# A change to a kernel

A Trainium2 kernel in raw Bass. Each change is traced through the code before it is run; then its result is given, and at the end why.

## The inputs

From the reference program:

~~~python
D_MODEL = 1024
BATCH = 1
SEQ = 256
DEPTH = 2
PL_DIM = 256
N_EVEN = (DEPTH + 1) // 2
N_ODD = DEPTH // 2
CONV_A_WIDTH = D_MODEL
CONV_A_KERNEL = 3
GDN_HEADS = 8
GDN_HEAD_DIM = 128
GDN_WIDTH = GDN_HEADS * GDN_HEAD_DIM
GDN_CONV_KERNEL = 4
GDN_CHUNK = 64
HGRN_HEAD_DIM = 128
HGRN_WIDTH = 2 * D_MODEL
HGRN_HEADS = HGRN_WIDTH // HGRN_HEAD_DIM
HGRN_CHUNK = 32
EVEN_IN = 4 * CONV_A_WIDTH + 4 * GDN_WIDTH + 2 * GDN_HEADS
EVEN_MIX = CONV_A_WIDTH + GDN_WIDTH
ODD_IN = 4 * HGRN_WIDTH
ODD_MIX = HGRN_WIDTH
DEEPNORM_ALPHA = (2.0 * DEPTH) ** 0.25
DEEPNORM_BETA = (8.0 * DEPTH) ** -0.25
NORM_EPS = 1e-5
DEPTH_2 = 1
N_MIXERS = 3
RMS_EPS = 1e-6
BLOCK = 128
NEG = -1e30
SWA_HEAD_DIM = 64
SWA_HEADS = D_MODEL // SWA_HEAD_DIM
SWA_KV_HEADS = SWA_HEADS // 8
SWA_GROUP = SWA_HEADS // SWA_KV_HEADS
WINDOW = 128
SB_HEAD_DIM = 64
SB_HEADS = D_MODEL // SB_HEAD_DIM
RET_QK_DIM = 256
RET_HEADS = D_MODEL // RET_QK_DIM
RET_V_DIM = 2 * RET_QK_DIM
D_FF = 4 * D_MODEL
def setup_inputs(seed=0):
    out = dict(first_inputs(seed))
    for name, value in second_inputs(seed + 1).items():
        if name != "x":
            out[name + "_2"] = value
    return out
def setup_inputs(seed=0):
    import zlib
    import numpy as np
    out = dict(_drawn_inputs(seed))
    spreads = {}
    factors = {'gdn_norm_g': 8.0,
     'lower_bounds': 8.0,
     'hgrn_norm_g': 8.0,
     'attn_norm_2': 6.432,
     'mlp_norm_2': 9.416,
     'final_norm_2': 8.113,
     'swa_sinks_2': 8.0}
    for name, (base, spread) in spreads.items():
        noise = np.random.default_rng([zlib.crc32(name.encode()), seed]).standard_normal(out[name].shape)
        drawn = base * np.exp(spread * noise) if base else spread * noise
        out[name] = __import__('jax').numpy.asarray(drawn.astype(out[name].dtype))
    for name, factor in factors.items():
        out[name] = (out[name] * factor).astype(out[name].dtype)
    return out
~~~

## The kernel

This version passes the check below. Parts that the changes do not touch are left out, as marked.

~~~python
from contextlib import ExitStack
import concourse.bass as bass
from concourse import mybir
F32 = mybir.dt.float32
F32R = mybir.dt.float32r
I32 = mybir.dt.int32
ALU = mybir.AluOpType
ACT = mybir.ActivationFunctionType
AX_X = mybir.AxisListType.X
P = 128
T = 256
NT = T // P
D = 1024
KT = D // P
COLS = 512
RAWK = 4
SPLK = 2
NRAW = 6
NSPL = 6
AHEAD = 5
GH = 8
HH = 16
AH = 16
AD = 64
ALPHA = 4.0 ** 0.25
EPS = 1e-5
RMS_EPS = 1e-6
LEVELS = [1, 2, 4, 8, 16, 32, 64]
STACK_A = 96
CONV_A, LB, LNG, LNB, ATTN, MLPN, GDNG, HGRNG, STACK_B = 0, 24, 56, 72, 88, 96, 104, 105, 106
C_ID, C_UPTO, C_AFTER, C_ONES = 0, P, 2 * P, 3 * P
# ... lines 32 to 34 left out
C_DIST = C_PICK + len(LEVELS) * P // 2
# ... lines 36 to 39 left out
GD_PARTS = ("gd_k", "gd_q", "gd_v", "gd_z")
GD_COLUMNS = {"gd_q": 0, "gd_k": 1, "gd_v": 2, "gd_z": 3}
HG_PARTS = ("hg_f", "hg_q", "hg_v", "hg_z")
HG_COLUMNS = {"hg_q": 0, "hg_f": 1, "hg_v": 2, "hg_z": 3}
SKEW = 10
# ... lines 45 to 48 left out
def load_list():
    def chunks(name, first, n):
        return [(name, first + i, 0, half) for i in range(n) for half in range(2)]
    def out_projection(name):
        first = [(name, c, 0, half) for c in range(2) for half in range(2)]
# ... lines 54 to 63 left out
LOADS = load_list()
SPLITS = 2 * len(LOADS)
FIRST_SPLIT = {}
UNITS_DONE = {}
for _n, (_name, _i, _g, _half) in enumerate(LOADS):
    FIRST_SPLIT.setdefault((_name, _i, _g), 2 * _n)
# ... lines 70 to 74 left out
for _i in range(HH // 2):
    UNITS_DONE[("qf", _i)] = UNITS_DONE[("hg_q", _i)]
    UNITS_DONE[("vz", _i)] = UNITS_DONE[("hg_z", _i)]
GROUPS = [("x_t", 0), ("x_t", 1)] + [(name, p) for p in range(GH // 2) for name in ("gd_kq", "gd_vz")] + [("hcbz", j) for j in range(KT)]
GROUPS += [("out_even", 0), ("out_even", 1)]
# ... lines 80 to 86 stand in the diff
    PAIR[_g] = _last if _g[0] == "score" and _g[1] > 0 else 1 - _last
    BEFORE[_g] = _used[PAIR[_g]]
    _used[PAIR[_g]] += 1
    _last = PAIR[_g]
TURNED = {g: i + 1 for i, g in enumerate(g for g in GROUPS if g not in UNITS_DONE)}
# ... lines 92 to 94 left out
GDN_AT = {GDN_FIRST[half] + n: (half, s) for half in range(2) for s, n in enumerate(GDN_BEHIND)}
Q_SPREAD = 128.0
PE_STEPS = [(s, g) for s in range(GSTEPS) for g in range(2) if (s, g) not in ((17, 1), (18, 0))]
DVE_STEPS = PE_STEPS
def pe_step(half, s, g):
# ... lines 100 to 105 stand in the diff
def build(nc, a, consts, out):
    with ExitStack() as ctx:
        def sem(name):
            return ctx.enter_context(nc.semaphore(name))
        def sb(name, shape, dt=F32, stack=ctx):
            return stack.enter_context(nc.sbuf_tensor(name, shape, dt))
        raw = sb("raw", [P, NRAW, SPLK * COLS])
        whi = sb("whi", [P, NSPL, SPLK * COLS], F32R)
        wlo = sb("wlo", [P, NSPL, SPLK * COLS], F32R)
        con = sb("con", [P, C_ALL])
        colA = sb("colA", [P, STACK_A])
        colB = sb("colB", [P, STACK_B])
        lbc = sb("lbc", [P, 7, HH])
        xtok = sb("xtok", [P, NT, D])
        x_hi = sb("x_hi", [P, KT, T], F32R)
        x_lo = sb("x_lo", [P, KT, T], F32R)
        ya_hi = sb("ya_hi", [P, KT, T], F32R)
        ya_lo = sb("ya_lo", [P, KT, T], F32R)
        with ExitStack() as ph:
# ... lines 125 to 131 stand in the diff
        ident = con[:, C_ID:C_ID + P]
        upto = con[:, C_UPTO:C_UPTO + P]
        after = con[:, C_AFTER:C_AFTER + P]
        ones = con[:, C_ONES:C_ONES + P]
# ... lines 136 to 138 left out
        ndist = con[:, C_DIST:C_DIST + 3 * P]
# ... lines 140 to 174 left out
        zt = sb("zt", [P, NT, D])
        gb = sb("gb", [P, 2, D])
        eg = sb("eg", [P, 2, COLS])
        xf = sb("xf", [P, 2, 2 * T])
        ptk = sb("ptk", [P, NT, T])
        p_hi = sb("p_hi", [P, NT, T], F32R)
        p_lo = sb("p_lo", [P, NT, T], F32R)
        stats = sb("stats", [P, NT, 2, 6])
        mv = sb("mv", [P, NT, 4])
        root = sb("root", [P, T])
        with ExitStack() as ph:
# ... lines 186 to 196 stand in the diff
            hi, lo, b = ((ya_hi, ya_lo, 0), (yb_hi, yb_lo, 8))[c // 2] if c < 4 else (ac_hi, ac_lo, 16)
            return hi[:, 4 * c - b:4 * c - b + 4, :], lo[:, 4 * c - b:4 * c - b + 4, :]
        DB = [[ctx.enter_context(nc.psum_tensor(f"dense{i}{j}", [P, 512], F32)) for j in range(2)] for i in range(2)]
        SB = [ctx.enter_context(nc.psum_tensor(f"bank{i}", [P, 512], F32)) for i in range(4)]
# ... lines 201 to 204 left out
        split_used = sem("split_used")
# ... lines 206 to 212 left out
        sinks_loaded = sem("sinks_loaded")
# ... lines 214 to 232 left out
        x_ready = sem("x_ready")
# ... lines 234 to 261 left out
        r_done = sem("r_done")
# ... lines 263 to 298 left out
        hg_hi = sem("hg_hi")
        hg_ready = sem("hg_ready")
        att_in = sem("att_in")
        att_neg = sem("att_neg")
# ... lines 303 to 308 stand in the diff
        att_hi = sem("att_hi")
        att_ready = sem("att_ready")
        relu_done = sem("relu_done")
        a_hi_done = sem("a_hi_done")
        a_ready = sem("a_ready")
        final_done = sem("final_done")
        vec_chain, act_chain = sem("vec_chain"), sem("act_chain")
        def pair_of(name, i):
            return DB[PAIR[(name, i)]]
        def unit_slot(u):
            return raw[:, u % NRAW, :]
        def weights(c, part):
            name, i, g, half = c
            k0 = (g * KT + half * RAWK + part * SPLK) * P
            def rows(w, n=SPLK):
# ... lines 324 to 326 left out
            if name in GD_COLUMNS:
                first = (4 + GD_COLUMNS[name]) * D + i * 2 * P
                return wide(a["w_in_even"][0][:, first:first + 2 * P])
            if name == "hcbz":
                return rows(a["w_in_even"][0][:, 0:4 * D]).rearrange("p k (s c) -> p k s c", s=4)[:, :, :, i * P:(i + 1) * P]
            if name in HG_COLUMNS:
                first = HG_COLUMNS[name] * 2 * D + i * 2 * P
                return wide(a["w_in_odd"][0][:, first:first + 2 * P])
            if name == "pl":
                return a["w_pl"][i][part * P:(part + 1) * P, :].rearrange("(k p) c -> p k c", p=P)
            tensor, layer, col = {"out_even": ("w_out_even", 0, i), "out_odd": ("w_out_odd", 0, i), "gate": ("w_pl_gate", i // 2, i % 2),
                                  "q_att": ("swa_w_qkv_2", 0, i), "o_att": ("swa_w_o_2", 0, i),
                                  "up": ("mlp_w_up_2", 0, i), "down": ("mlp_w_down_2", 0, i)}[name]
            w = a[tensor][layer]
            return rows(w[:, col * COLS:(col + 1) * COLS])
        ready_at = []
        total = [0] * NRAW
# ... lines 344 to 349 stand in the diff
            def load_x(c):
                cols = slice(c * COLS, (c + 1) * COLS)
                for i in range(NT):
                    sp.dma_start(xtok[:, i, cols], a["x"][0, i * P:(i + 1) * P, cols]).then_inc(x_loaded[c], 16)
            load_x(0)
            for u in range(SPLITS):
                c, part, slot = LOADS[u // 2], u % 2, u % NRAW
                if u == 1:
                    load_x(1)
                if u == NRAW:
                    for row, name in ((CONV_A, "conv_a_w"), (LB, "lower_bounds"), (LNG, "ln_g"), (LNB, "ln_b"), (ATTN, "attn_norm_2"),
                                      (MLPN, "mlp_norm_2"), (GDNG, "gdn_norm_g"), (HGRNG, "hgrn_norm_g")):
# ... lines 362 to 376 left out
                elif c[0] == "hcbz":
                    d, w = dst.rearrange("p (k s c) -> p k s c", k=SPLK, s=4), weights(c, part)
                    for k in range(SPLK):
                        sp.dma_start(d[:, k], w[:, k]).then_inc(raw_ready[slot], 16)
                else:
                    w = weights(c, part)
                    sp.dma_start(dst.rearrange("p (k c) -> p k c", k=w.shape[1]), w).then_inc(raw_ready[slot], 16)
            for i in range(NT):
                sp.wait_ge(final_done, 2 * i + 1)
                sp.dma_start(out[0, i * P:(i + 1) * P, 0:COLS], zt[:, i, 0:COLS]).then_inc(stored, 16)
        @block.gpsimd
# ... lines 388 to 397 stand in the diff
                    pool.wait_ge(split_used, u - NSPL + 1)
                slot, half = u % NSPL, SPLK * COLS // 2
                first = half if u < FIRST_SPLIT[("up", 0, 0)] else 0
                if first:
                    pool.tensor_tensor(wlo[:, slot, 0:half], unit_slot(u)[:, 0:half], whi[:, slot, 0:half].bitcast(F32), ALU.subtract)
                pool.tensor_tensor(wlo[:, slot, first:2 * half], unit_slot(u)[:, first:2 * half], whi[:, slot, first:2 * half].bitcast(F32),
                                   ALU.subtract).then_inc(lo_done, 1)
                beside = u - FIRST_SPLIT[("q_att", 1, 0)] - AHEAD
# ... lines 406 to 411 left out
        def _(pe):
            at = {"unit": 0}
# ... lines 414 to 440 left out
            def token_unit(name, i, q, xh, xl, start, stop):
                wh, wl = unit_ready()
                bank = pair_of(name, i)
                for kk in range(SPLK):
                    k = q * SPLK + kk
                    for t in range(NT):
                        tok = slice(t * P, (t + 1) * P)
# ... lines 448 to 450 left out
            def dense_feature(name, i, q, xh, xl):
                feature_unit(name, i, q, xh, xl).then_inc(split_used, 1)
            def transposes(name, first, src, source_ready, counts, halves=range(2)):
                for c in halves:
                    pe.wait_ge(source_ready, counts[c])
                    group_start(name, first + c)
                    bank = pair_of(name, first + c)
                    for b in range(2):
                        for j in range(2):
                            for t in range(NT):
                                k = 4 * c + 2 * b + j
                                last = pe.transpose(bank[b][:, j * T + t * P:j * T + (t + 1) * P], src[:, t, k * P:(k + 1) * P], ident)
                    last.then_inc(turned, 1)
            def token_half(u, bank, t, q, xh, xl, start, stop):
                wh, wl = unit_ready(u)
                tok = slice(t * P, (t + 1) * P)
                for kk in range(SPLK):
                    k = q * SPLK + kk
                    last = three(bank[:, :], (xh[:, k, tok], xl[:, k, tok]), (wh[:, kk, :], wl[:, kk, :]),
                                 start=start and kk == 0, stop=stop and kk == SPLK - 1)
                return last
# ... lines 472 to 484 left out
            def layer_tail(layer):
                first = at["unit"] - SKEW
# ... lines 487 to 502 left out
                for k in range(2):
                    wh, wl = unit_ready(first + 16 + k)
                    for t in range(NT):
                        tok = slice(t * P, (t + 1) * P)
# ... lines 507 to 564 left out
            def gd_dense(n):
                p, part, half = n // 8, GD_PARTS[n // 2 % 4], n % 2
# ... lines 567 to 584 left out
            def unit(g_buf, u):
# ... lines 586 to 588 left out
            def gdn(half, s):
                for g in range(2):
# ... lines 591 to 593 left out
                    tok = slice(g * P, (g + 1) * P)
# ... lines 595 to 698 left out
            def hg_dense(g):
                p, part, half = g // 8, HG_PARTS[g // 2 % 4], g % 2
# ... lines 701 to 708 left out
                if g == 1:
                    last.then_inc(split_used, 2)
                elif g != 2:
                    last.then_inc(split_used, 1)
            def hg_levels(p, k):
                par, s = p % 2, LEVELS[k - 1]
# ... lines 715 to 737 left out
            def hg_out(p):
                par = p % 2
# ... lines 740 to 784 left out
            for q in range(4):
                wh, wl = unit_ready()
                for kk in range(SPLK):
                    k = q * SPLK + kk
                    for t in range(2):
                        cols = slice(t * P, (t + 1) * P)
                        three(bank[0][:, t * T:(t + 1) * T], (wh[:, kk, cols], wl[:, kk, cols]), (x_hi[:, k, :], x_lo[:, k, :]),
                              start=(k == 0 and t == 0), stop=(k == KT - 1))
                        last = three(bank[1][:, t * P:(t + 1) * P], (x_hi[:, k, cols], x_lo[:, k, cols]),
                                     (wh[:, kk, 2 * P:3 * P], wl[:, kk, 2 * P:3 * P]), start=(k == 0 and t == 0), stop=(k == KT - 1))
                last.then_inc(split_used, 1)
            def o_unit(c, q):
                if q == 0:
# ... lines 798 to 803 stand in the diff
                    if t == 0:
                        pe.wait_ge(att_in, 4)
                    if t == 4:
                        pe.wait_ge(att_in, 6)
                    group_start("score", t)
                    bank = pair_of("score", t)
                    for j in range(2):
                        part = slice(j * AD, (j + 1) * AD)
                        pe.matmul(bank[j][:, 0:T], qa[part, t, P:T], ka[part, t // 4, :], start=True, stop=True)
                        last = pe.matmul(bank[j][:, T:T + P], qa[part, t, 0:P], ka[part, t // 4, 0:P], start=True, stop=True)
# ... lines 814 to 838 stand in the diff
                    for j in range(2):
                        part = slice(j * AD, (j + 1) * AD)
                        probs = pt[:, r % 2, :]
                        pe.matmul(SB[r % 2][part, 0:P], va[:, 0, v], probs[:, (4 + j) * P:(5 + j) * P], start=True, stop=True)
# ... lines 843 to 859 stand in the diff
            for g in range(4):
                for c in range(2):
                    if g == 0:
                        group_start("down", c)
                    for q in range(4):
# ... lines 865 to 868 left out
                        bank = pair_of("down", c)
                        for kk in range(SPLK):
                            for t in range(NT):
                                tok = slice(t * P, (t + 1) * P)
# ... lines 873 to 875 left out
                        last.then_inc(split_used, 1)
        @block.scalar
        def _(act):
            raised = {}
            at = {"unit": 0}
            def link(ins, sem_=act_chain):
                ins.then_inc(sem_, 1)
                settle(sem_)
            def settle(sem_):
                raised[id(sem_)] = raised.get(id(sem_), 0) + 1
                act.wait_ge(sem_, raised[id(sem_)])
# ... lines 887 to 890 left out
            def split_until(end):
                while at["unit"] < min(end, SPLITS):
                    u = at["unit"]
                    act.wait_ge(raw_ready[u % NRAW], ready_at[u])
                    if u >= NSPL:
                        act.wait_ge(split_used, u - NSPL + 1)
                        act.wait_ge(lo_done, u - NSPL + 1)
                    act.activation(whi[:, u % NSPL, :], unit_slot(u), ACT.Copy).then_inc(hi_done, 1)
                    at["unit"] += 1
            def group_ready(name, i):
                if (name, i) in UNITS_DONE:
                    act.wait_ge(split_used, UNITS_DONE[(name, i)])
                else:
                    act.wait_ge(turned, TURNED[(name, i)])
            def take_hi(src, hi, base, parts=range(4)):
                for b in parts:
                    act.wait_ge(xf_done, base + b + 1)
                    act.activation(hi[:, 2 * b:2 * b + 2, :], src[:, b % 2, :].rearrange("p (k t) -> p k t", k=2), ACT.Copy).then_inc(xhi_done, 1)
                    settle(xhi_done)
            def take_p(layer):
                act.wait_ge(p_t, layer + 1)
                act.activation(p_hi[:, :, :], SB[0][:, :].rearrange("p (k t) -> p k t", k=2), ACT.Copy).then_inc(p_hi_done, 1)
                settle(p_hi_done)
            def load_rows(layer):
                act.dma_start(ptk[:, :, :], a["p"][layer, 0].rearrange("(t p) c -> p t c", p=P)).then_inc(p_loaded, 16)
                act.dma_start(gb[:, 0, :], a["ln_g"][layer:layer + 1, :].broadcast_to([P, D])).then_inc(norm_rows, 16)
                act.dma_start(gb[:, 1, :], a["ln_b"][layer:layer + 1, :].broadcast_to([P, D])).then_inc(norm_rows, 16)
            def rstd(n, eps):
# ... lines 919 to 921 left out
                act.activation(mv[:, :, 2:3], mv[:, :, 2:3], ACT.Exp, scale=-0.5).then_inc(rstd_done, 1)
# ... lines 923 to 926 left out
            act.dma_start(gate_rows[:, 0, :], a["a_log"][0:1, :].broadcast_to([P, GH])).then_inc(rows_loaded, 16)
            act.dma_start(gate_rows[:, 1, :], a["dt_bias"][0:1, :].broadcast_to([P, GH])).then_inc(rows_loaded, 16)
# ... lines 929 to 934 left out
            act.activation(tail_hi[:, :, :], tail_w[:, :, :], ACT.Copy).then_inc(tail_split, 1)
            settle(tail_split)
            def gates():
                act.wait_ge(tail_turned, 1)
                act.activation(gt[:, 0:2, :, :].rearrange("p s t h -> p t s h"),
                    SB[1][:, T:T + 32].rearrange("p (t s h) -> p t s h", t=2, s=2), ACT.Copy).then_inc(tail_copied, 1)
# ... lines 941 to 944 left out
                act.activation(gate_rows[:, 0, :], gate_rows[:, 0, :], ACT.Exp).then_inc(gates_tanh, 1)
# ... lines 946 to 948 left out
                act.activation(gt[:, 4, :, :], gt[:, 4, :, :], ACT.Ln, bias=1.0).then_inc(gates_log, 1)
                settle(gates_log)
                tables(SILU_TABLES)
            PART = {"k": (0, GH, 0), "q": (1, 0, 1), "v": (2, 2 * GH, 0)}
            def conv_taps(p, part):
                si, col, b = PART[part]
# ... lines 955 to 986 left out
            def gdn(half, s):
                for g in range(2):
# ... lines 989 to 998 left out
                    if s == 18:
                        act.wait_ge(gdn_vector, dve_step(half, 17, 0))
                        hh = 4 * half + 2 * g
                        link(act.activation(B[:, :].rearrange("p (h t) -> p h t", h=2), qT[:, hh:hh + 2, :], ACT.Square,
                                            scale=(EPS * P * Q_SPREAD) ** 0.5))
# ... lines 1004 to 1113 left out
            def x2_high(layer, c, t):
                act.wait_ge(x2_turned, part_count(layer, c, t))
                bank, tok = pair_of(OUT[layer], c)[t], slice(t * P, (t + 1) * P)
# ... lines 1117 to 1124 left out
            def layer_end(layer):
                first = FIRST_SPLIT[(OUT[layer], 0, 0)]
# ... lines 1127 to 1152 left out
            def hg_forget(p):
# ... lines 1154 to 1158 left out
                for i in range(2):
                    h, cols = 2 * p + i, slice(i * T, (i + 1) * T)
                    act.activation(bank[:, cols], fth[:, cols], ACT.Identity, scale=lbc[:, 5, h:h + 1], bias=lbc[:, 4, h:h + 1]).then_inc(hg_decay, 1)
# ... lines 1162 to 1169 left out
            def hg_value(p):
# ... lines 1171 to 1173 left out
                act.activation(vtok[:, p % 2, :], pair_of("vz", p)[0][:, :], ACT.Copy).then_inc(hg_v, 1)
# ... lines 1175 to 1188 left out
            def hg_root(p):
# ... lines 1190 to 1192 left out
                act.activation(SB[3][:, :], SB[3][:, :], ACT.Exp, scale=-0.5).then_inc(hg_rs, 1)
                settle(hg_rs)
                tables(SILU_TABLES)
            def hg_high(p):
                act.wait_ge(hg_y, p + 1)
                hi = (ya_hi, yb_hi)[p // 4]
                act.activation(hi[:, 2 * (p % 4):2 * (p % 4) + 2, :], SB[3][:, :].rearrange("p (h t) -> p h t", h=2), ACT.Copy).then_inc(hg_hi, 1)
# ... lines 1200 to 1221 left out
            load_rows(1)
            layer_end(1)
            split_until(FIRST_SPLIT[("q_att", 0, 0)] + 1 + AHEAD)
            rstd(0, RMS_EPS)
# ... lines 1226 to 1258 stand in the diff
                bank = pair_of("up", c)
                for b in range(2):
                    act.wait_ge(relu_done, 2 * c + b + 1)
                    link(act.activation(bank[b][:, :], bank[b][:, :], ACT.Square))
                    act.activation(act_tiles(c)[0][:, 2 * b:2 * b + 2, :], bank[b][:, :].rearrange("p (k t) -> p k t", k=2), ACT.Copy).then_inc(a_hi_done, 1)
                    settle(a_hi_done)
            split_until(SPLITS)
            for i in range(NT):
                act.wait_ge(mean_done, 3 + i)
                link(act.activation(mv[:, i, 2:3], mv[:, i, 1:2], ACT.Ln, bias=RMS_EPS))
                act.activation(mv[:, i, 2:3], mv[:, i, 2:3], ACT.Exp, scale=-0.5).then_inc(rstd_done, 1)
                settle(rstd_done)
            act.wait_ge(final_done, 2)
            act.dma_start(out[0, 0:P, COLS:D], zt[:, 0, COLS:D]).then_inc(stored, 16)
            act.wait_ge(final_done, 4)
            act.dma_start(out[0, P:T, COLS:D], zt[:, 1, COLS:D]).then_inc(stored, 16)
            act.wait_ge(stored, 64)
        @block.vector
        def _(vec):
            raised = {}
            def link(ins, sem_=vec_chain):
                ins.then_inc(sem_, 1)
                settle(sem_)
            def settle(sem_):
                raised[id(sem_)] = raised.get(id(sem_), 0) + 1
                vec.wait_ge(sem_, raised[id(sem_)])
            def group_ready(name, i):
                if (name, i) in UNITS_DONE:
                    vec.wait_ge(split_used, UNITS_DONE[(name, i)])
                else:
                    vec.wait_ge(turned, TURNED[(name, i)])
            def free(name, i):
                vec.sem_inc(pair_free[PAIR[(name, i)]], 1)
            def take(name, first, src, hi, lo, base, gain=None, offset=None, parts=range(4)):
                def low(b):
                    vec.wait_ge(xhi_done, base + b + 1)
                    vec.tensor_tensor(lo[:, 2 * b:2 * b + 2, :], src[:, b % 2, :].rearrange("p (k t) -> p k t", k=2),
                        hi[:, 2 * b:2 * b + 2, :].bitcast(F32), ALU.subtract).then_inc(x_ready, 1)
                    settle(x_ready)
                for b in parts:
                    c, half = b // 2, b % 2
                    if half == 0:
                        group_ready(name, first + c)
                    bank = pair_of(name, first + c)[half]
                    if gain is None:
                        vec.tensor_copy(src[:, b % 2, :], bank[:, :]).then_inc(xf_done, 1)
                        settle(xf_done)
                    else:
                        for j in range(2):
                            k = 2 * b + j
                            o, i_ = src[:, b % 2, j * T:(j + 1) * T], bank[:, j * T:(j + 1) * T]
                            sig = xf_done if j else vec_chain
                            if offset is None:
                                link(vec.tensor_scalar(o, i_, colB[:, gain + k:gain + k + 1], None, ALU.mult), sig)
                            else:
                                link(vec.tensor_scalar(o, i_, colB[:, gain + k:gain + k + 1], colB[:, offset + k:offset + k + 1],
                                    ALU.mult, ALU.add), sig)
                    if half == 1:
                        free(name, first + c)
                    if b > parts[0]:
                        low(b - 1)
                low(parts[-1])
# ... lines 1321 to 1323 left out
            vec.tensor_tensor(tail_lo[:, :, :], tail_w[:, :, :], tail_hi[:, :, :].bitcast(F32), ALU.subtract).then_inc(tail_low, 1)
# ... lines 1325 to 1328 left out
            def gates():
# ... lines 1330 to 1339 left out
                vec.scalar_tensor_tensor(gt[:, 5, :, :], gt[:, 5, :, :], -1.0,
                    gate_rows[:, 0, :].unsqueeze(1).broadcast_to([P, NT, GH]), ALU.mult, ALU.mult).then_inc(gates_ready, 1)
# ... lines 1342 to 1389 left out
            def gdn(half, s):
                for g in range(2):
# ... lines 1392 to 1448 left out
                    elif s == 19:
# ... lines 1450 to 1453 left out
                        vec.scalar_tensor_tensor(o_gated[g].rearrange("p (h t) -> p h t", h=2), A[:, :].rearrange("p (h t) -> p h t", h=2),
                            colB[:, GDNG:GDNG + 1], szb[:, hh:hh + 2, :], ALU.mult, ALU.mult).then_inc(gdn_vector, 1)
# ... lines 1456 to 1460 left out
            def gdn_low(half):
                for g in range(2):
                    vec.wait_ge(gdn_hi, 2 * half + g + 1)
                    hh = 4 * half + 2 * g
                    vec.tensor_tensor(yb_lo[:, hh:hh + 2, :], VB[:, g, :].rearrange("p (h t) -> p h t", h=2),
                        yb_hi[:, hh:hh + 2, :].bitcast(F32), ALU.subtract).then_inc(gdn_ready, 1)
# ... lines 1467 to 1482 left out
            def ya_low(j):
                vec.wait_ge(ya_hi_done, j + 1)
                vec.tensor_tensor(ya_lo[:, j, :], pair_of("hcbz", j)[1][:, 0:T], ya_hi[:, j, :].bitcast(F32), ALU.subtract).then_inc(ya_ready, 1)
                settle(ya_ready)
                free("hcbz", j)
            for n in range(GD_STEPS):
# ... lines 1489 to 1492 left out
                if n == 12:
                    vec.wait_ge(stack_t, 2)
                    vec.tensor_copy(colB[:, :], SB[2][:, 0:STACK_B]).then_inc(cols_taken, 1)
# ... lines 1496 to 1523 left out
            def take_p(layer):
                vec.wait_ge(p_hi_done, layer + 1)
                vec.tensor_tensor(p_lo[:, :, :], SB[0][:, :].rearrange("p (k t) -> p k t", k=2), p_hi[:, :, :].bitcast(F32),
                    ALU.subtract).then_inc(p_ready, 1)
# ... lines 1528 to 1546 stand in the diff
                if squares:
                    link(vec.tensor_tensor(mv[:, :, 3:4], mv[:, :, 0:1], mv[:, :, 0:1], ALU.mult))
                    vec.tensor_tensor(mv[:, :, 1:2], mv[:, :, 1:2], mv[:, :, 3:4], ALU.add).then_inc(mean_done, 1)
                    settle(mean_done)
            def out_residual(layer, t):
                for c in range(2):
                    if t == 0:
                        vec.wait_ge(out_half, 2 * layer + c + 1)
                    else:
                        vec.wait_ge(split_used, FIRST_SPLIT[(OUT[layer], 0, 0)] + 14 + 2 * c)
                    bank, cols = pair_of(OUT[layer], c)[t], slice(c * COLS, (c + 1) * COLS)
                    link(vec.scalar_tensor_tensor(bank[:, :], xtok[:, t, cols], ALPHA, bank[:, :], ALU.mult, ALU.add))
# ... lines 1559 to 1570 left out
            def ln_low(layer, t):
                for c in range(2):
                    vec.wait_ge(ln_hi, part_count(layer, t, c))
                    four_, tok = slice(4 * c, 4 * c + 4), slice(t * P, (t + 1) * P)
                    vec.tensor_tensor(ya_lo[:, four_, tok], pair_of(OUT[layer], c)[t][:, :].rearrange("p (k t) -> p k t", k=4),
                        ya_hi[:, four_, tok].bitcast(F32), ALU.subtract).then_inc(ln_ready, 1)
                    settle(ln_ready)
            def gated(layer, c, t):
                n = 2 * c + t
                vec.wait_ge(gate_tanh, 4 * layer + n + 1)
                vec.wait_ge(split_used, FIRST_SPLIT[("pl", layer, 0)] + 2)
# ... lines 1582 to 1586 left out
            def x2_low(layer, c, t):
                vec.wait_ge(x2_hi, part_count(layer, c, t))
                bank, tok = pair_of(OUT[layer], c)[t], slice(t * P, (t + 1) * P)
# ... lines 1590 to 1639 left out
            def level(p, k):
                s, par = LEVELS[k - 1], p % 2
# ... lines 1642 to 1658 left out
            for g in range(HG_STEPS):
# ... lines 1660 to 1665 left out
                for p in range(HH // 2):
# ... lines 1667 to 1671 left out
                    if r == 14:
                        vec.wait_ge(hg_sq, p + 1)
                        vec.wait_ge(hg_z, p + 1)
                        vec.scalar_tensor_tensor(yg[:, :], SB[3][:, :], colB[:, HGRNG:HGRNG + 1], szo[:, p % 2, :], ALU.mult, ALU.mult).then_inc(hg_yg, 1)
# ... lines 1676 to 1680 left out
                    if r == 17:
# ... lines 1682 to 1684 left out
                        vec.tensor_tensor(lo[:, tiles, :], SB[3][:, :].rearrange("p (h t) -> p h t", h=2), hi[:, tiles, :].bitcast(F32),
                            ALU.subtract).then_inc(hg_ready, 1)
# ... lines 1687 to 1691 left out
            def queries(c):
                group_ready("q_att", c)
                bank = pair_of("q_att", c)
                for b in range(2):
                    vec.scalar_tensor_tensor(qa[:, 4 * c + 2 * b:4 * c + 2 * b + 2, :], bank[b][:, :].rearrange("p (k t) -> p k t", k=2),
                        AD ** -0.5, root[:, :].unsqueeze(1).broadcast_to([P, 2, T]), ALU.mult, ALU.mult).then_inc(att_in, 1)
                    settle(att_in)
                free("q_att", c)
# ... lines 1700 to 1702 left out
            group_ready("kv_att", 0)
            bank = pair_of("kv_att", 0)
            vec.tensor_tensor(ka[:, :, :], bank[0][:, :].rearrange("p (k t) -> p k t", k=2),
                root[:, :].unsqueeze(1).broadcast_to([P, 2, T]), ALU.mult).then_inc(att_in, 1)
            settle(att_in)
            link(vec.tensor_scalar(va[:, 0, :], bank[1][:, 0:P], mv[:, 0, 2:3], None, ALU.mult))
# ... lines 1709 to 1755 stand in the diff
                group_ready("up", c)
                bank = pair_of("up", c)
                for b in range(2):
                    tiles = bank[b][:, :].rearrange("p (k t) -> p k t", k=2)
                    vec.scalar_tensor_tensor(tiles, tiles, 0.0, root[:, :].unsqueeze(1).broadcast_to([P, 2, T]), ALU.max, ALU.mult).then_inc(relu_done, 1)
                    settle(relu_done)
                hi, lo = act_tiles(c)
                for b in range(2):
                    vec.wait_ge(a_hi_done, 2 * c + b + 1)
                    two = slice(2 * b, 2 * b + 2)
                    vec.tensor_tensor(lo[:, two, :], bank[b][:, :].rearrange("p (k t) -> p k t", k=2), hi[:, two, :].bitcast(F32),
                        ALU.subtract).then_inc(a_ready, 1)
                    settle(a_ready)
                free("up", c)
            for c in range(2):
                group_ready("down", c)
                for i in range(NT):
                    o = xtok[:, i, c * COLS:(c + 1) * COLS]
                    link(vec.tensor_tensor(o, o, pair_of("down", c)[i][:, :], ALU.add))
                    part_stats(c, i)
                    if c == 1:
                        link(vec.bn_aggr(mv[:, i, 0:2], stats[:, i, :, :].rearrange("p c s -> p (c s)")))
                        vec.scalar_tensor_tensor(mv[:, i, 1:2], mv[:, i, 0:1], mv[:, i, 0:1], mv[:, i, 1:2], ALU.mult, ALU.add).then_inc(mean_done, 1)
                        settle(mean_done)
            vec.wait_ge(norm_rows, 80)
            for i in range(NT):
                vec.wait_ge(rstd_done, 3 + i)
                for c in range(2):
                    cols = slice(c * COLS, (c + 1) * COLS)
                    vec.scalar_tensor_tensor(zt[:, i, cols], xtok[:, i, cols], mv[:, i, 2:3], gb[:, 0, cols], ALU.mult, ALU.mult).then_inc(final_done, 1)
# ... lines 1786 to 1826 left out
~~~

## The check

Each version is built for the chip and then run in the instruction-level simulator with its race detector on. The run must end, and the outputs must be finite and agree with the reference within bounds. A version can fail by a data race, a semaphore race, a deadlock, NaN or inf, wrong values, a read of memory that it has not written, or a refusal by the build. The simulator fills memory that was never written with NaN and refuses most reads of bytes that still belong to an earlier tile. The race detector takes semaphore waits and drains, with what follows from them, as order. Queue order serves between TensorE's matmuls and transposes, except in the row-tile case below; on another engine it does not order a compute instruction's write after an earlier compute instruction's read, whatever the distance. It also counts as data races, when nothing orders them, two engines on one PSUM bank and 32-partition quadrant, reads included; two matmuls from different row tiles of one tiling mode into one bank and quadrant; and two Pool instructions in which different Q7 cores both read or both write the same 16 partitions, the cores being counted from each operand's start partition. A wait on an engine's compute instruction covers its earlier compute instructions. Most reads of SBUF or PSUM bytes last written under another tensor's name are refused, padding included.

## Change 1, to the kernel above

~~~diff
--- before.py
+++ after.py
@@ -80,7 +80,7 @@
 GROUPS += [(name, p) for p in range(HH // 2) for name in ("qf", "vz")]
 GROUPS += [("out_odd", 0), ("out_odd", 1)]
 GROUPS += [("q_att", 0), ("kv_att", 0), ("q_att", 1)] + [("score", t) for t in range(8)]
-GROUPS += [("o_att", 0), ("o_att", 1), ("mlp_t", 0), ("mlp_t", 1)] + [("up", c) for c in range(8)] + [("down", 0), ("down", 1)]
+GROUPS += [("o_att", 0), ("o_att", 1)] + [("up", c) for c in range(8)] + [("down", 0), ("down", 1)]
 PAIR, BEFORE = {}, {}
 _used, _last = [0, 0], 1
 for _g in GROUPS:
@@ -100,6 +100,7 @@
     return half * len(PE_STEPS) + PE_STEPS.index((s, g)) + 1
 def dve_step(half, s, g):
     return half * len(DVE_STEPS) + DVE_STEPS.index((s, g)) + 1
+LG = 3 * P + 2
 OUT = ("out_even", "out_odd")
 def part_count(layer, first, second):
     return 4 * layer + 2 * first + second + 1
@@ -125,7 +126,7 @@
             qT = sb("qT", [P, GH, T], stack=ph)
             kT = sb("kT", [P, GH, T], stack=ph)
         with ExitStack() as ph:
-            lg = sb("lg", [P, 3, 6 * P], stack=ph)
+            lg = sb("lg", [P, 3, 2 * LG], stack=ph)
             pt = sb("pt", [P, 2, 6 * P], stack=ph)
         yb_hi = sb("yb_hi", [P, GH, T], F32R)
         yb_lo = sb("yb_lo", [P, GH, T], F32R)
@@ -186,11 +187,9 @@
             qa = sb("qa", [P, KT, T], stack=ph)
             ka = sb("ka", [P, 2, T], stack=ph)
             va = sb("va", [P, 2, P], stack=ph)
-            dg = sb("dg", [P, 2, 4 * P], stack=ph)
             rsum = sb("rsum", [P, 2, 4], stack=ph)
             sink_row = sb("sink_row", [P, AH], stack=ph)
-            nsink = sb("nsink", [P, AH], stack=ph)
-            st_att = sb("st_att", [P, 2, 4, 4], stack=ph)
+            st_att = sb("st_att", [P, 2, 2, 4], stack=ph)
         ac_hi = sb("ac_hi", [P, 16, T], F32R)
         ac_lo = sb("ac_lo", [P, 16, T], F32R)
         def act_tiles(c):
@@ -303,6 +302,12 @@
         att_exp = sem("att_exp")
         att_t = sem("att_t")
         att_pt = sem("att_pt")
+        att_pt_first = sem("att_pt_first")
+        att_sink = sem("att_sink")
+        o_half = sem("o_half")
+        mlp_turned = sem("mlp_turned")
+        mlp_hi = sem("mlp_hi")
+        mlp_ready = sem("mlp_ready")
         att_scale = sem("att_scale")
         att_root = sem("att_root")
         att_o = sem("att_o")
@@ -344,6 +349,8 @@
         for u in range(SPLITS):
             total[u % NRAW] += 16 * {"kv_att": 6, "hcbz": 2}.get(LOADS[u // 2][0], 1)
             ready_at.append(total[u % NRAW])
+        def score_block(t, head, b):
+            return lg[:, t % 3, LG * head + (P + 1) * b:LG * head + (P + 1) * b + P]
         block = ctx.enter_context(nc.Block())
         @block.sync
         def _(sp):
@@ -388,10 +395,11 @@
         def _(pool):
             def scales(t):
                 pool.wait_ge(att_root, t + 1)
-                if t - 1 > 0:
-                    pool.wait_ge(att_t, t - 1)
-                pool.tensor_tensor(dg[:, t % 2, :].rearrange("p (u c) -> p u c", u=4), ident.unsqueeze(1).broadcast_to([P, 4, P]),
-                                   rsum[:, t % 2, :].unsqueeze(2).broadcast_to([P, 4, P]), ALU.mult).then_inc(att_scale, 1)
+                rows = lg[:, t % 3, :].rearrange("p (h c) -> p h c", h=2)
+                for first, n, col in ((0, 2 * P + 1, 0), (2 * P + 2, P, 2)):
+                    o = rows[:, :, first:first + n]
+                    ins = pool.tensor_tensor(o, o, rsum[:, t % 2, col:col + 2].unsqueeze(2).broadcast_to([P, 2, n]), ALU.mult)
+                ins.then_inc(att_scale, 1)
             for u in range(SPLITS):
                 pool.wait_ge(hi_done, u + 1)
                 if u >= NSPL:
@@ -798,6 +806,13 @@
                     group_start("o_att", c)
                 pe.wait_ge(att_ready, 2 * q + 2)
                 token_unit("o_att", c, q, ya_hi, ya_lo, q == 0, q == 3).then_inc(split_used, 1)
+            def mlp_transposes(c, t):
+                pe.wait_ge(r_done, 2 * t + c + 1)
+                bank = pair_of("o_att", c)[t]
+                for j in range(4):
+                    k = 4 * c + j
+                    last = pe.transpose(bank[:, j * P:(j + 1) * P], xtok[:, t, k * P:(k + 1) * P], ident)
+                last.then_inc(mlp_turned, 1)
             dense_feature("q_att", 1, 0, x_hi, x_lo)
             for t in range(11):
                 if t < 8:
@@ -814,25 +829,23 @@
                     last.then_inc(turned, 1)
                 if t < 3:
                     dense_feature("q_att", 1, t + 1, x_hi, x_lo)
-                if t == 6:
-                    o_unit(0, 0)
-                if t in (8, 9):
-                    o_unit(t - 8, 9 - t)
+                if t in (6, 8, 9, 10):
+                    o_unit(t // 9, {6: 0, 8: 1, 9: 0, 10: 1}[t])
                 if 2 <= t < 10:
                     r = t - 2
-                    pe.wait_ge(att_exp, r + 1)
                     pe.wait_ge(att_scale, r + 1)
                     if r > 0:
                         pe.wait_ge(att_pt, r)
+                        pe.wait_ge(att_pt_first, r)
                     for j in range(6):
                         b = SB[2][:, j * P:(j + 1) * P] if j < 4 else SB[3][:, (j - 4) * P:(j - 3) * P]
-                        head, tile, block = (j // 2, 0, j % 2) if j < 4 else (j - 4, 1, 2)
-                        last = pe.matmul(b, lg[:, r % 3, (3 * head + block) * P:(3 * head + block + 1) * P],
-                                         dg[:, r % 2, (2 * tile + head) * P:(2 * tile + head + 1) * P], start=True, stop=True)
+                        head, block_ = (j // 2, j % 2) if j < 4 else (j - 4, 2)
+                        last = pe.transpose(b, score_block(r, head, block_), ident)
                     last.then_inc(att_t, 1)
                 if t >= 3:
                     r = t - 3
                     pe.wait_ge(att_pt, r + 1)
+                    pe.wait_ge(att_pt_first, r + 1)
                     if r - 1 > 0:
                         pe.wait_ge(att_ready, r - 1)
                     v = slice((r // 4) * AD, (r // 4 + 1) * AD)
@@ -843,17 +856,28 @@
                         pe.matmul(SB[r % 2][part, P:T], va[:, 0, v], probs[:, 2 * j * P:(2 * j + 1) * P], start=True, stop=False)
                         last = pe.matmul(SB[r % 2][part, P:T], va[:, 1, v], probs[:, (2 * j + 1) * P:(2 * j + 2) * P], start=False, stop=True)
                     last.then_inc(att_o, 1)
-            for c, q in ((1, 1), (0, 2), (0, 3), (1, 2), (1, 3)):
-                o_unit(c, q)
-                if (c, q) == (1, 2):
-                    transposes("mlp_t", 0, xtok, r_done, [2], range(1))
+            first = at["unit"]
+            at["unit"] += 4
+            for t, c, q in ((0, 0, 2), (0, 1, 2), (0, 0, 3), (0, 1, 3), (1, 0, 2), (1, 0, 3), (1, 1, 2), (1, 1, 3)):
+                pe.wait_ge(att_ready, 2 * q + 2)
+                last = token_half(first + 2 * c + q - 2, pair_of("o_att", c)[t], t, q, ya_hi, ya_lo, False, q == 3)
+                if t == 1:
+                    last.then_inc(split_used, 1)
+                elif q == 3:
+                    last.then_inc(o_half, 1)
+                if (t, c, q) == (1, 0, 2):
+                    mlp_transposes(0, 0)
+                if (t, c, q) == (1, 0, 3):
+                    mlp_transposes(1, 0)
+                if (t, c, q) == (1, 1, 2):
+                    mlp_transposes(0, 1)
             for c in range(8):
                 for q in range(4):
                     if c == 0:
-                        pe.wait_ge(x_ready, 4 + q + 1)
+                        pe.wait_ge(mlp_ready, 3 + q // 2)
                     dense_feature("up", c, q, x_hi, x_lo)
                     if c == 0 and q == 0:
-                        transposes("mlp_t", 0, xtok, r_done, [2, 4], range(1, 2))
+                        mlp_transposes(1, 1)
                 if c == 0:
                     pe.wait_ge(rstd_done, 2)
                     root_row()
@@ -1226,33 +1250,52 @@
             act.dma_start(sink_row[:, :], a["swa_sinks_2"][0:1, :].broadcast_to([P, AH])).then_inc(sinks_loaded, 16)
             act.dma_start(gb[:, 0, :], a["final_norm_2"].rearrange("(o n) -> o n", o=1).broadcast_to([P, D])).then_inc(norm_rows, 16)
             split_until(FIRST_SPLIT[("q_att", 1, 0)] + AHEAD)
+            def sinks(t):
+                rows = lg[:, t % 3, :].rearrange("p (h c) -> p h c", h=2)[:, :, P:2 * P + 2:P + 1]
+                act.activation(rows, sink_row[:, 2 * t:2 * t + 2].unsqueeze(2).broadcast_to([P, 2, 2]), ACT.Copy, scale=-1.0).then_inc(att_sink, 1)
+                settle(att_sink)
+            act.wait_ge(sinks_loaded, 16)
+            for t in range(3):
+                sinks(t)
             for t in range(11):
                 if t < 4:
                     split_until(FIRST_SPLIT[("q_att", 1, 0)] + t + 1 + AHEAD)
                 if t < 8:
                     act.wait_ge(att_neg, t + 1)
-                    if t - 1 > 0:
-                        act.wait_ge(att_scale, t - 1)
                     for r in range(4):
                         head, tile = r % 2, r // 2
-                        part = lg[:, t % 3, 3 * head * P + tile * T:3 * head * P + T + tile * P]
-                        act.activation(part, part, ACT.Exp, bias=st_att[:, t % 2, 1, r:r + 1], accum_out=st_att[:, t % 2, 3, r:r + 1]).then_inc(act_chain, 1)
-                        settle(act_chain)
-                    act.activation(st_att[:, t % 2, 2, :], st_att[:, t % 2, 2, :], ACT.Exp).then_inc(att_exp, 1)
-                    settle(att_exp)
+                        part = lg[:, t % 3, LG * head:LG * head + 2 * P + 1] if tile == 0 else lg[:, t % 3, LG * head + 2 * P + 1:LG * (head + 1)]
+                        act.activation(part, part, ACT.Exp, bias=st_att[:, t % 2, 0, r:r + 1], scale=-1.0,
+                                       accum_out=st_att[:, t % 2, 1, r:r + 1]).then_inc(att_exp, 1)
+                        settle(att_exp)
+                    if t + 3 < 8:
+                        sinks(t + 3)
                 if 2 <= t < 10:
                     act.wait_ge(att_t, t - 1)
                     if t - 3 > 0:
                         act.wait_ge(att_o, t - 3)
-                    link(act.activation(pt[:, t % 2, 0:4 * P], SB[2][:, :], ACT.Copy))
-                    act.activation(pt[:, t % 2, 4 * P:6 * P], SB[3][:, 0:2 * P], ACT.Copy).then_inc(att_pt, 1)
-                    settle(att_pt)
+                    act.activation(pt[:, t % 2, 4 * P:6 * P], SB[3][:, 0:2 * P], ACT.Copy).then_inc(att_pt_first, 1)
+                    settle(att_pt_first)
                 if t >= 3:
                     act.wait_ge(att_o, t - 2)
                     act.activation(ya_hi[:, t - 3, :], SB[(t - 3) % 2][:, 0:T], ACT.Copy).then_inc(att_hi, 1)
                     settle(att_hi)
+            split_until(FIRST_SPLIT[("o_att", 0, 0)] + 8)
+            def mlp_high(c, t):
+                act.wait_ge(mlp_turned, 2 * t + c + 1)
+                bank, tok = pair_of("o_att", c)[t], slice(t * P, (t + 1) * P)
+                for j in range(4):
+                    k = 4 * c + j
+                    link(act.activation(x_hi[:, k, tok], bank[:, j * P:(j + 1) * P], ACT.Copy, scale=colB[:, MLPN + k:MLPN + k + 1]),
+                         mlp_hi if j == 3 else act_chain)
+            mlp_high(0, 0)
+            split_until(FIRST_SPLIT[("up", 0, 0)] + 1)
+            mlp_high(1, 0)
+            split_until(FIRST_SPLIT[("up", 0, 0)] + 2)
+            mlp_high(0, 1)
+            split_until(FIRST_SPLIT[("up", 0, 0)] + 4)
+            mlp_high(1, 1)
             split_until(FIRST_SPLIT[("up", 0, 0)] + AHEAD)
-            take_hi(xf, x_hi, 4)
             rstd(1, RMS_EPS)
             for c in range(8):
                 split_until(FIRST_SPLIT[("up", c, 0)] + 4 + AHEAD)
@@ -1528,19 +1571,6 @@
                 settle(p_ready)
             def part_stats(c, i):
                 link(vec.bn_stats(stats[:, i, c, :], xtok[:, i, c * COLS:(c + 1) * COLS]))
-            def residual(name, alpha, turn=None):
-                for c in range(2):
-                    group_ready(name, c)
-                    bank = pair_of(name, c)
-                    for i in range(NT):
-                        o = xtok[:, i, c * COLS:(c + 1) * COLS]
-                        vec.scalar_tensor_tensor(o, o, alpha, bank[i][:, :], ALU.mult, ALU.add).then_inc(r_done, 1)
-                        settle(r_done)
-                    free(name, c)
-                    if turn is not None:
-                        turn(c)
-                    for i in range(NT):
-                        part_stats(c, i)
             def row_stats(squares):
                 for i in range(NT):
                     link(vec.bn_aggr(mv[:, i, 0:2], stats[:, i, :, :].rearrange("p c s -> p (c s)")), mean_done if i and not squares else vec_chain)
@@ -1709,47 +1739,77 @@
             vec.tensor_scalar(va[:, 1, :], bank[1][:, P:2 * P], mv[:, 1, 2:3], None, ALU.mult).then_inc(att_in, 1)
             settle(att_in)
             free("kv_att", 0)
-            vec.wait_ge(sinks_loaded, 16)
-            link(vec.tensor_scalar(nsink[:, :], sink_row[:, :], -1.0, None, ALU.mult))
             def scores(t):
                 group_ready("score", t)
                 bank = pair_of("score", t)
                 par = t % 2
                 if t - 2 > 0:
                     vec.wait_ge(att_t, t - 2)
+                rows = lg[:, t % 3, :].rearrange("p (h c) -> p h c", h=2)
                 for j in range(2):
-                    link(vec.scalar_tensor_tensor(lg[:, t % 3, 3 * j * P:3 * (j + 1) * P], ndist, 2.0 ** (-8.0 * (2 * t + j + 1) / AH),
-                        bank[j][:, 0:3 * P], ALU.mult, ALU.add))
+                    blocks = bass.AP(lg, (t % 3) * 2 * LG + j * LG, [[3 * 2 * LG, P], [P + 1, 3], [1, P]])
+                    link(vec.scalar_tensor_tensor(blocks, ndist.rearrange("p (b c) -> p b c", b=3), -2.0 ** (-8.0 * (2 * t + j + 1) / AH),
+                        bank[j][:, 0:3 * P].rearrange("p (b c) -> p b c", b=3), ALU.mult, ALU.subtract))
                 free("score", t)
-                rows = lg[:, t % 3, :].rearrange("p (h c) -> p h c", h=2)
-                link(vec.tensor_reduce(st_att[:, par, 0, 0:2], rows[:, :, 0:2 * P], AX_X, ALU.max))
-                link(vec.tensor_reduce(st_att[:, par, 0, 2:4], rows[:, :, 2 * P:3 * P], AX_X, ALU.max))
-                two = [x[:, 2 * t:2 * t + 2].unsqueeze(1).broadcast_to([P, 2, 2]) for x in (sink_row, nsink)]
-                mx, ng, ex = [st_att[:, par, i, :].rearrange("p (b h) -> p b h", b=2) for i in range(3)]
-                link(vec.scalar_tensor_tensor(ng, mx, -1.0, two[1], ALU.mult, ALU.min))
-                vec.tensor_tensor(ex, two[0], ng, ALU.add).then_inc(att_neg, 1)
+                vec.wait_ge(att_sink, t + 1)
+                link(vec.tensor_reduce(st_att[:, par, 0, 0:2], rows[:, :, 0:2 * P + 1], AX_X, ALU.min))
+                vec.tensor_reduce(st_att[:, par, 0, 2:4], rows[:, :, 2 * P + 1:LG], AX_X, ALU.min).then_inc(att_neg, 1)
                 settle(att_neg)
             def scales(t):
                 par = t % 2
-                vec.wait_ge(att_exp, t + 1)
-                link(vec.tensor_tensor(st_att[:, par, 3, :], st_att[:, par, 3, :], st_att[:, par, 2, :], ALU.add))
+                vec.wait_ge(att_exp, 4 * t + 4)
                 if t - 1 > 0:
                     vec.wait_ge(att_scale, t - 1)
-                vec.reciprocal(rsum[:, par, :], st_att[:, par, 3, :]).then_inc(att_root, 1)
+                vec.reciprocal(rsum[:, par, :], st_att[:, par, 1, :]).then_inc(att_root, 1)
                 settle(att_root)
-            for t in range(13):
-                if t >= 5:
-                    r = t - 5
-                    vec.wait_ge(att_hi, r + 1)
-                    vec.tensor_tensor(ya_lo[:, r, :], SB[r % 2][:, 0:T], ya_hi[:, r, :].bitcast(F32), ALU.subtract).then_inc(att_ready, 1)
-                    settle(att_ready)
+            def probs_turned(t):
+                vec.wait_ge(att_t, t + 1)
+                if t - 1 > 0:
+                    vec.wait_ge(att_o, t - 1)
+                vec.tensor_copy(pt[:, t % 2, 0:4 * P], SB[2][:, :]).then_inc(att_pt, 1)
+                settle(att_pt)
+            for t in range(12):
                 if t < 8:
                     scores(t)
                 if 1 <= t < 9:
                     scales(t - 1)
+                if 2 <= t < 10:
+                    probs_turned(t - 2)
+                if t >= 4:
+                    r = t - 4
+                    vec.wait_ge(att_hi, r + 1)
+                    vec.tensor_tensor(ya_lo[:, r, :], SB[r % 2][:, 0:T], ya_hi[:, r, :].bitcast(F32), ALU.subtract).then_inc(att_ready, 1)
+                    settle(att_ready)
                 if t == 3:
                     queries(1)
-            residual("o_att", 1.0, turn=lambda c: take("mlp_t", 0, xf, x_hi, x_lo, 4, MLPN, parts=range(2 * c, 2 * c + 2)))
+            def o_residual(c, t):
+                if t == 0:
+                    vec.wait_ge(o_half, c + 1)
+                else:
+                    vec.wait_ge(split_used, FIRST_SPLIT[("o_att", 0, 0)] + 6 + 2 * c)
+                o = xtok[:, t, c * COLS:(c + 1) * COLS]
+                vec.tensor_tensor(o, o, pair_of("o_att", c)[t][:, :], ALU.add).then_inc(r_done, 1)
+                settle(r_done)
+            def mlp_low(c, t):
+                vec.wait_ge(mlp_hi, 2 * t + c + 1)
+                bank, tok = pair_of("o_att", c)[t], slice(t * P, (t + 1) * P)
+                for j in range(4):
+                    k = 4 * c + j
+                    link(vec.scalar_tensor_tensor(x_lo[:, k, tok], bank[:, j * P:(j + 1) * P], colB[:, MLPN + k:MLPN + k + 1],
+                        x_hi[:, k, tok].bitcast(F32), ALU.mult, ALU.subtract), mlp_ready if j == 3 else vec_chain)
+                if t == 1:
+                    free("o_att", c)
+            o_residual(0, 0)
+            o_residual(1, 0)
+            mlp_low(0, 0)
+            o_residual(0, 1)
+            mlp_low(1, 0)
+            o_residual(1, 1)
+            mlp_low(0, 1)
+            mlp_low(1, 1)
+            for c in range(2):
+                for i in range(NT):
+                    part_stats(c, i)
             row_stats(True)
             take_root_row(2)
             for c in range(8):
~~~

### Trace

1. Hunks in order.
 - `GROUPS` drops the `mlp_t` groups.
 - `LG = 3 * P + 2` = 386; `lg` grows from 768 to 772 floats per slot.
 - `dg` and `nsink` go; `st_att` shrinks to two rows.
 - Semaphores `att_pt_first`, `att_sink`, `o_half`, `mlp_turned`, `mlp_hi`, `mlp_ready` are new.
 - `score_block` addresses `lg` by head and block.
 - Pool `scales` multiplies `lg` in place by `rsum` and no longer builds diagonals.
 - TensorE: `mlp_transposes` into `o_att` banks, probability matmuls become transposes, the `o_att` tail is reordered.
 - ScalarE: `sinks`, `Exp` with scale -1, half of the `pt` copy, `mlp_high`; the `att_scale` wait goes.
 - VectorE: negated logits, min reduce, `probs_turned`, `o_residual`, `mlp_low`; `residual` goes.

2. Layout of a head in `lg`. `score_block` starts blocks at 0, 129 and 258, so the columns are 0..127, 129..256 and 258..385. The slice `P:2 * P + 2:P + 1` gives columns 128 and 257, the two sinks. Tile 0 is `0:2 * P + 1` = 0..256, with the sink at 128; tile 1 is 257..385, with the sink at 257. The hand-built AP has partition step 3*772/… = `3 * 2 * LG` = 2316 elements, which is one row of `[P, 3, 772]`, and block step 129; the last element is 258+127 = 385. It stays inside the head.

3. Is the arithmetic right? `ndist * -slope - bank` is the negated logit, `sinks` writes the negated sink, and the min is minus the maximum. `Exp` with `scale=-1.0` and that min as bias gives exp(logit - max). The accumulator includes the sink, so the reciprocal is the softmax factor. `rsum` columns are r = 2*tile + head, and `rsum[..., col:col + 2]` with col 0 and 2 matches. The algebra holds.

4. Who touches the sink columns, and in what order? Pool runs `(0, 2 * P + 1, 0)`: columns 0..256, read and written, column 128 among them. The second range, `(2 * P + 2, P, 2)`, is 258..385 and skips 257. ScalarE runs, straight after the four `Exp` of t, `if t + 3 < 8: sinks(t + 3)`, and since (t+3)%3 = t%3 it writes columns 128 and 257 of the very slot that Pool is about to scale for t.

5. First trip, t=0. ScalarE raises `att_exp` to 4, settles, then `sinks(3)` writes `lg[:, 0]` column 128 of both heads. VectorE `scales(0)` waits `att_exp` 4 and raises `att_root` to 1; Pool then reads and writes `lg[:, 0]` columns 0..256. Both branches start from `att_exp` 4. Might a wait order them indirectly? ScalarE has none between its `Exp` and `sinks`; the block's removed line `act.wait_ge(att_scale, t - 1)` was its only wait on Pool's scaling there, and for t=0 it would not have applied. In the other direction, Pool waits `hi_done`, and ScalarE raises that at the top of each trip t < 4, after `sinks(t + 2)`. The Pool lines that call `scales` are left out, so for t = 0..2 the call could sit behind a unit split after `sinks(t + 3)`. Those trips cannot be settled from print.

6. A trip where that route is closed: t=4. ScalarE splits inside the loop only for `t < 4`, the last unit being `FIRST_SPLIT[("q_att", 1, 0)] + 3 + AHEAD`, at the top of trip 3. The next split is `split_until(FIRST_SPLIT[("o_att", 0, 0)] + 8)`, after the loop. The loop itself waits `att_t` up to 8, and TensorE raises that only behind `att_scale` 8. So Pool's `scales(4)` cannot stand behind a later `hi_done` without deadlock. Its order comes from `att_root` 5: VectorE, trip 5, has seen `att_exp` 20 and, through `scores(5)`, `att_sink` 6. `sinks(7)` is the eighth `att_sink` and comes after `att_exp` 20. Nothing places it before Pool's `scales(4)`.

7. The opposite order at t=4: has ScalarE heard that `scales(4)` is over when it issues `sinks(7)`? It has waited `att_neg` 5, for which VectorE waited `att_t` 2, and in trip 3 its own `att_t` 2 and `att_o` up to 1. `att_t` 5 would be needed and is waited for only in trip 6. So no order either way, on identical bytes: column 128 of both heads in slot 1, 128 partitions, a ScalarE write against a Pool read and write. The Trainium skill says that engines are independent and that unsynced concurrent access to one memory is a hazard. If Pool comes second, the sink of t=7 is also multiplied by `rsum`. The same holds for t=3 with `sinks(6)`: the units available end with the one split before `Exp` of trip 3.

8. Other accesses to that slot. `scores(t)` waits `att_t, t - 2`, which covers TensorE's reads of slot t%3 from t-3, and Pool's scaling through `att_scale`. It writes blocks only, not sinks, and its min waits `att_sink, t + 1`. That leaves the sink column without a guard only against Pool. `rsum` parity is guarded by `att_scale, t - 1`. `st_att` of parity t%2 is rewritten by `scores(t)` after VectorE's own `scales(t-2)`, which waited `att_exp`.

9. `pt` and banks. VectorE reads `SB[2]`, ScalarE `SB[3]`: different banks. TensorE waits both `att_pt` and `att_pt_first` before the next transposes. `ya_hi` and `ya_lo` both read `SB[r % 2]`, but `att_hi` orders them, and TensorE waits `att_ready, r - 1` before reuse.

10. The tail. `o_residual` order (0,0),(1,0),(0,1),(1,1) gives `r_done` 1..4, matching `2 * t + c + 1`. t=1 of c waits `split_used` at o_att+6 and +8; four `o_unit` calls plus two t=1 increments per c give exactly these. ScalarE's split of unit up+3 = o+11 needs `split_used` o+6, raised at (1,0,3), before the c=1 t=1 matmuls. `mlp_ready` 3 covers both c=0 tiles for q 0,1 and 4 covers c=1. `mlp_transposes(1, 1)` precedes q=2. No cycle appears.

11. Weighing. Shapes, algebra and the tail hold. The unordered pair `sinks(t + 3)` and Pool `scales(t)` on column 128 exists at least for t=3 and t=4 whatever the omitted Pool lines do, and likely from t=0. The race detector needs no unlucky schedule for it. Wrong sink values would be a second effect of the same fault. A data race is forecast.

Verdict before the run: it fails with a data race (chance of passing: 4 in 100).

### Result

The version failed with a data race.

~~~text
RaceCondition: Single-core race (core 0)
READ(lg) without proper synchronization with prior op WRITE(lg) which is Activation instruction #505, but this READ is only synchronized with Activation instructions through #504.
Prior Instruction I-10439 : ACT Activation wait:S[att_exp]>=16 out=[dt.float32@lg_set+128:[[2316, 128], [386, 2], [129, 2]]] in=[dt.float32@sink_row_set+12:[[16, 128], [1, 2], [0, 2]], 0, -1, 0] func=ActivationFunctionType.Copy  update:S[att_sink]++1
Current Instruction I-1436 :  PL TensorTensor wait:S[att_root]>=4 out=[dt.float32@lg_set:[[2316, 128], [386, 2], [1, 257]]] in=[dt.float32@lg_set:[[2316, 128], [386, 2], [1, 257]], dt.float32@rsum_set+4:[[8, 128], [1, 2], [0, 257]]] op=AluOpType.mult 
~~~

## Trying a fix

Steps 4 to 7 found it: I-10439 writes `lg` from offset 128 for `sinks(6)`, unordered with I-1436, the Pool scaling behind `att_root` 4. The write belongs behind a wait that covers that scaling; the existing `att_t` wait does, since TensorE waits `att_scale` first.

~~~diff
--- before.py
+++ after.py
@@ -1269,8 +1269,8 @@
                                        accum_out=st_att[:, t % 2, 1, r:r + 1]).then_inc(att_exp, 1)
                         settle(att_exp)
-                    if t + 3 < 8:
-                        sinks(t + 3)
                 if 2 <= t < 10:
                     act.wait_ge(att_t, t - 1)
+                    if t + 1 < 8:
+                        sinks(t + 1)
                     if t - 3 > 0:
                         act.wait_ge(att_o, t - 3)
~~~

In trip t, `att_t` t-1 implies `att_scale` t-1, so slot (t+1)%3 has been scaled before `sinks(t + 1)`. Trips 2 to 6 write sinks 3 to 7 in order, and the counts stay. VectorE already waits for that same `att_t` in `probs_turned` before `scores(t + 1)`, so no cycle appears. A second fault in the reworked tail, or one resting on left-out lines, is the remaining risk. Chance of passing: 86 in 100.

The patched version passed the check.

The run confirms that sinks 3 to 7, written behind the existing `act.wait_ge(att_t, t - 1)`, are ordered after the Pool scaling of the same slot; the patched version was not run on a chip. The patch cures the fault without a new wait. It gives up the early refill, since `sinks(t + 1)` now also stands behind TensorE's transposes of tile t-2, though sinks need only the scaling.

## Why change 1 failed

The rule, from the page's account of the check: the race detector takes only waits and drains, with what follows from them, as order between engines. Before the change the sinks lay in `sink_row` and `nsink`, outside `lg`, and Pool wrote `dg`, so Pool's scaling and the sinks shared no bytes.

On a chip the hazard is real, as the Trainium skill's overview says of unsynced access to one memory: if Pool reads before `sinks` and writes after it, the new sink is lost (not run on a chip).

The trace in hindsight. The forecast was right. Steps 4 to 7 decided it, and step 7's closing remark names the reported pair, `scales(3)` with `sinks(6)`. Step 1 slips where it says "half of the `pt` copy", but ScalarE keeps columns 4P to 6P, 2P of 6P, a third. Recounted: `LG` 386, row 2316, `att_exp` 20 for t=4, `att_t` 5, `r_done` 1..4 and o+6 all hold. Step 5 left t = 0..2 open for omitted Pool lines; step 11's "likely from t=0" gets no support, since the message names t=3. The left-out Pool lines may put the calls for t = 0..2 behind a split that follows `sinks(t + 3)`; the print does not settle this. Such an order would be no race, but Pool would then scale the new sink in column 128. The patched version's pass bears out steps 8 to 10 in the simulator.

To carry over. When padding or extra columns are placed inside a buffer that another engine reads or writes, compare each operand's exact column range with the columns refilled for a later trip of the same slot, and find the wait that orders the two.
